# A change to a kernel

A Trainium2 kernel in Tile. Each change is traced through the code before it is run; then its result is given, and at the end why.

## The inputs

From the reference program:

~~~python
D_MODEL = 1024
BATCH = 1
SEQ = 1024
DEPTH = 1
CHUNK = 64
Q_BLOCK = 128
HEAD_DIM = 64
N_HEADS_SB = 8
N_HEADS_FOX = 8
D_SB = N_HEADS_SB * HEAD_DIM
D_FOX = N_HEADS_FOX * HEAD_DIM
N_BRANCH = 2
IN_SIZES = (D_SB, D_SB, D_SB, D_SB,
            D_FOX, D_FOX, D_FOX, D_FOX,
            N_HEADS_FOX,
            N_BRANCH * D_MODEL)
D_IN = sum(IN_SIZES)
EPS = 1e-6
NEG_BIG = -1e30
kernel_name = "hybrid_stickbreaking_fox_gated_block"
_drawn_inputs = setup_inputs
def setup_inputs(seed: int = 0) -> dict:
    key = jax.random.key(seed)
    ks = jax.random.split(key, 12)
    f32 = jnp.float32
    d = D_MODEL
    x = jax.random.normal(ks[0], (BATCH, SEQ, d), f32)
    c = jax.random.normal(ks[1], (BATCH, d), f32)
    w_ada = jax.random.normal(ks[2], (DEPTH, d, 3 * d), f32) * (0.5 * d ** -0.5)
    b_ada = 0.02 * jax.random.normal(ks[3], (DEPTH, 3 * d), f32)
    norm_g = 1.0 + 0.02 * jax.random.normal(ks[4], (DEPTH, d), f32)
    w_in = jax.random.normal(ks[5], (DEPTH, d, D_IN), f32) * d ** -0.5
    b_forget = jax.random.uniform(ks[6], (DEPTH, N_HEADS_FOX), f32, 1.0, 4.0)
    w_o_sb = jax.random.normal(ks[7], (DEPTH, D_SB, d), f32) * D_SB ** -0.5
    w_o_fox = jax.random.normal(ks[8], (DEPTH, D_FOX, d), f32) * D_FOX ** -0.5
    b_gate = 0.02 * jax.random.normal(ks[9], (DEPTH, N_BRANCH * d), f32)
    w_out = jax.random.normal(ks[10], (DEPTH, d, d), f32) * d ** -0.5
    final_g = 1.0 + 0.02 * jax.random.normal(ks[11], (d,), f32)
    return {"x": x, "c": c, "w_ada": w_ada, "b_ada": b_ada, "norm_g": norm_g,
            "w_in": w_in, "b_forget": b_forget, "w_o_sb": w_o_sb, "w_o_fox": w_o_fox,
            "b_gate": b_gate, "w_out": w_out, "final_g": final_g}
def setup_inputs(seed=0):
    import zlib
    import numpy as np
    out = dict(_drawn_inputs(seed))
    spreads = {}
    factors = {'b_ada': 3.693, 'norm_g': 6.929, 'b_gate': 8.0, 'final_g': 2.826}
    for name, (base, spread) in spreads.items():
        noise = np.random.default_rng([zlib.crc32(name.encode()), seed]).standard_normal(out[name].shape)
        drawn = base * np.exp(spread * noise) if base else spread * noise
        out[name] = __import__('jax').numpy.asarray(drawn.astype(out[name].dtype))
    for name, factor in factors.items():
        out[name] = (out[name] * factor).astype(out[name].dtype)
    return out
~~~

## The kernel

This version passes the check below.

~~~python
from contextlib import ExitStack
import concourse.bass as bass
import concourse.tile as tile
from concourse import mybir
from concourse.masks import make_identity
from concourse._compat import with_exitstack
F32 = mybir.dt.float32
F32R = mybir.dt.float32r
AF = mybir.ActivationFunctionType
ALU = mybir.AluOpType
PSUM = bass.MemoryType.PSUM
DRAM = bass.MemoryType.DRAM
P = 128
S = 1024
D = 1024
HD = 64
KB = D // P
TB = S // P
NEG_BIG = -1e30
EPS = 1e-6
QA, KA, VA, ZA, QB, KBCOL, VB, ZB = (512 * i for i in range(8))
FCOL = 4096
GCOL = 4104
VDEFER = 4
GACT = 0
PVLAG = 2
SBLAG = 1
WB, WG, GOFF = 1.0, 1.0, 0.2
MW = (0.15, 0.2, 0.3, 0.35)
@with_exitstack
def tile_hybrid_block(ctx, tc, x, c, w_ada, b_ada, norm_g, w_in, b_forget,
                      w_o_sb, w_o_fox, b_gate, w_out, final_g, out):
    nc = tc.nc
    x2 = x[0]
    out2 = out[0]
    wada = w_ada[0]
    win = w_in[0].rearrange("(kb p) n -> p kb n", p=P)
    wout = w_out[0]
    const = ctx.enter_context(tc.tile_pool(name="const", bufs=1))
    ps_z = ctx.enter_context(tc.tile_pool(name="ps_z", bufs=3, space=PSUM))
    ps_acc = ctx.enter_context(tc.tile_pool(name="ps_acc", bufs=2, space=PSUM))
    ps_tp = ctx.enter_context(tc.tile_pool(name="ps_tp", bufs=2, space=PSUM))
    ps_pv = ctx.enter_context(tc.tile_pool(name="ps_pv", bufs=1, space=PSUM))
    dram = ctx.enter_context(tc.tile_pool(name="dram", bufs=1, space=DRAM))
    gd = [dram.tile([P, S], F32, name=f"gd{i}") for i in range(16)]
    yd = [dram.tile([P, S], F32, name=f"yd{i}") for i in range(8)]
    fd = dram.tile([8, S], F32, name="fd")
    gated = dram.tile([1, D], F32, name="gated")
    nc.scalar.preload_act_table_set("natural_log_exp_and_others")
    def z_tile():
        return ps_z.tile([P, 512], F32, name="z", tag="z")
    def tp_tile():
        return ps_tp.tile([P, 512], F32, name="tp", tag="tp")
    ident = const.tile([P, P], F32, name="ident")
    make_identity(nc, ident)
    ones = const.tile([P, 1], F32, name="ones")
    nc.vector.memset(ones, 1.0)
    rows = const.tile([56, P], F32, name="rows")
    nc.sync.dma_start(rows[0:8, :], c[0].rearrange("(j p) -> j p", p=P))
    nc.sync.dma_start(rows[8:24, :], b_ada[0, 0:2048].rearrange("(j p) -> j p", p=P))
    nc.sync.dma_start(rows[24:32, :], norm_g[0].rearrange("(j p) -> j p", p=P))
    nc.sync.dma_start(rows[32:48, :], b_gate[0].rearrange("(j p) -> j p", p=P))
    bfg = const.tile([8, 1], F32, name="bfg")
    nc.sync.dma_start(bfg, b_forget[0].rearrange("(h o) -> h o", o=1))
    cols = const.tile([P, 48], F32, name="cols")
    pt = tp_tile()
    nc.tensor.transpose(pt[:, :48], rows[:48, :], ident[:48, :48])
    nc.vector.tensor_copy(cols, pt[:, :48])
    cT = cols[:, 0:8]
    b_shift, b_scale = cols[:, 8:16], cols[:, 16:24]
    gT = cols[:, 24:32]
    bg = cols[:, 32:48]
    nbg = const.tile([P, KB], F32, name="nbg")
    nc.vector.tensor_scalar(nbg, bg[:, 0:KB], -1.0, None, ALU.mult)
    amul = const.tile([P, KB], F32, name="amul")
    ashf = const.tile([P, KB], F32, name="ashf")
    hpool = ctx.enter_context(tc.tile_pool(name="hpool", bufs=16))
    wpool = ctx.enter_context(tc.tile_pool(name="wpool", bufs=2))
    def h_tile(dt, name):
        return hpool.tile([P, S], dt, name=name, tag="h")
    hhi = [h_tile(F32R, "hhi") for k in range(KB)]
    hlo = [h_tile(F32R, "hlo") for k in range(KB)]
    def load_raw(src, shape, name="wraw"):
        raw = wpool.tile(shape, F32, name=name, tag="wraw", bufs=3)
        nc.sync.dma_start(raw, src)
        return raw
    def split(hi, lo, raw, pool=False):
        nc.scalar.copy(hi, raw)
        (nc.gpsimd if pool else nc.vector).tensor_sub(lo, raw, hi)
        return hi, lo
    def load_w(src, shape, pool=False):
        raw = load_raw(src, shape)
        whi = wpool.tile(shape, F32R, name="whi", tag="whi")
        wlo = wpool.tile(shape, F32R, name="wlo", tag="wlo")
        return split(whi, wlo, raw, pool)
    def wcol(col0):
        return win[:, :, col0:col0 + P]
    WSH = [P, KB, P]
    def mm3(ps, w, x, first, last):
        nc.tensor.matmul(ps, w[0], x[0], start=first, stop=False)
        nc.tensor.matmul(ps, w[0], x[1], start=False, stop=False)
        nc.tensor.matmul(ps, w[1], x[0], start=False, stop=last)
    def proj_mm(ps, w, hf, k, first, last):
        t = slice(hf * 512, hf * 512 + 512)
        mm3(ps, (w[0][:, k, :], w[1][:, k, :]), (hhi[k][:, t], hlo[k][:, t]), first, last)
    def newton_rsqrt(pool, r, a, n=1):
        u = pool.tile([P, n], F32, name="nwt", tag="nwt", bufs=2)
        nc.vector.tensor_mul(u, r, r)
        nc.vector.tensor_mul(u, u, a)
        nc.vector.tensor_scalar(u, u, -0.5, 1.5, ALU.mult, ALU.add)
        nc.vector.tensor_mul(r, r, u)
    with tc.tile_pool(name="start", bufs=1) as sp:
        xt = []
        for t in range(TB):
            xx = sp.tile([P, D], F32, name=f"x{t}")
            nc.sync.dma_start(xx, x2[t * P:(t + 1) * P, :])
            xt.append(xx)
        adas = {}
        def load_ada(k):
            ada = sp.tile([P, KB, 2, P], F32, name="ada", tag="ada", bufs=4)
            for j in range(2):
                nc.sync.dma_start(
                    ada[:, :, j, :],
                    wada[:, j * D + k * P: j * D + (k + 1) * P].rearrange("(q p) n -> p q n", p=P))
            adas[k] = ada
        raws = []
        for k, col in enumerate((QA, KA, VA)):
            raws.append(load_raw(wcol(col), WSH))
            load_ada(k)
        xnT = sp.tile([P, KB, S], F32, name="xnT")
        for t0, t1 in ((0, 3), (3, 6), (6, 8)):
            n = t1 - t0
            ssum = sp.tile([P, n], F32, name="ssum", tag="ssum", bufs=2)
            for t in range(t0, t1):
                sq = sp.tile([P, D], mybir.dt.bfloat16, name="sq")
                nc.scalar.activation(sq, xt[t], AF.Square, accum_out=ssum[:, t - t0:t - t0 + 1])
            inv = sp.tile([P, n], F32, name="inv", tag="inv", bufs=2)
            nc.vector.tensor_scalar(ssum, ssum, 1.0 / D, EPS, ALU.mult, ALU.add)
            nc.scalar.activation(inv, ssum, AF.Ln)
            nc.scalar.activation(inv, inv, AF.Exp, scale=-0.5)
            newton_rsqrt(sp, inv, ssum, n)
            for t in range(t0, t1):
                nc.vector.tensor_scalar(xt[t], xt[t], inv[:, t - t0:t - t0 + 1], None, ALU.mult)
                for b, copy in ((0, nc.vector.tensor_copy), (1, nc.scalar.copy)):
                    pt = z_tile()
                    for k in range(4):
                        kk = 4 * b + k
                        nc.tensor.transpose(pt[:, k * P:(k + 1) * P], xt[t][:, kk * P:(kk + 1) * P], ident)
                    copy(xnT[:, 4 * b:4 * b + 4, t * P:(t + 1) * P], pt.rearrange("p (a b) -> p a b", a=4))
        first_w = []
        for i, raw in enumerate(raws):
            pool, nm = (wpool, ("whi", "wlo")) if i < 2 else (sp, ("vhi", "vlo"))
            first_w.append(split(pool.tile(WSH, F32R, name=nm[0]), pool.tile(WSH, F32R, name=nm[1]), raw, True))
        def modulate(k):
            if k not in adas:
                load_ada(k)
            ada = adas[k]
            am = sp.tile([P, 2, 2, P], F32, name="am", tag="am", bufs=2)
            for q in range(KB):
                o = am[:, q % 2]
                if q < 2:
                    nc.vector.tensor_scalar(o, ada[:, q], cT[:, q:q + 1], None, ALU.mult)
                else:
                    nc.vector.scalar_tensor_tensor(o, ada[:, q], cT[:, q:q + 1], o, ALU.mult, ALU.add)
            pm = ps_pv.tile([P, 512], F32, name="pv", tag="pv")
            for j in range(2):
                for i in range(2):
                    nc.tensor.matmul(pm[:, j:j + 1], am[:, i, j, :], ones, start=i == 0, stop=i == 1)
            nc.vector.tensor_add(ashf[:, k:k + 1], pm[:, 0:1], b_shift[:, k:k + 1])
            nc.vector.tensor_add(amul[:, k:k + 1], pm[:, 1:2], b_scale[:, k:k + 1])
            nc.vector.scalar_tensor_tensor(amul[:, k:k + 1], amul[:, k:k + 1], 1.0, gT[:, k:k + 1],
                                           ALU.add, ALU.mult)
            h32 = xnT[:, k, :]
            nc.scalar.activation(h32, h32, AF.Identity, bias=ashf[:, k:k + 1], scale=amul[:, k:k + 1])
            split(hhi[k], hlo[k], h32, pool=True)
        accs = [[z_tile(), z_tile()], [z_tile(), tp_tile()],
                [ps_acc.tile([P, 512], F32, name="acc", tag="acc") for _ in range(2)]]
        for k in range(2):
            modulate(k)
        for k in range(KB):
            if k + 2 < KB:
                modulate(k + 2)
            for w, a in zip(first_w, accs):
                for hf in range(2):
                    proj_mm(a[hf], w, hf, k, k == 0, k == KB - 1)
    class Unit:
        def __init__(self, gen, load=None):
            self.gen, self.load = gen, load
        def preload(self):
            if self.load is not None:
                self.load()
                self.load = None
    class Filler:
        def __init__(self):
            self.units, self.debt, self.last, self.later = [], 0.0, None, []
        def defer(self, steps, fn):
            self.later.append([steps, fn])
        def flush(self):
            while self.later:
                self.later.pop(0)[1]()
        def run(self, steps):
            self.debt += steps
            while self.units and self.debt >= 0.5 and self.last is not False:
                u = self.units[0]
                u.preload()
                for v in self.units[1:3]:
                    if v.load is not None:
                        v.preload()
                        break
                if next(u.gen, None) is None:
                    self.units.pop(0)
                    if u is self.last:
                        self.last = False
                else:
                    self.debt -= 1.0
                    for d in self.later:
                        d[0] -= 1
                    while self.later and self.later[0][0] <= 0:
                        self.later.pop(0)[1]()
        def finish(self, unit):
            if unit in self.units:
                self.debt = 0.0
            while unit in self.units:
                self.run(1.0)
            self.flush()
    filler = Filler()
    at = ctx.enter_context(tc.tile_pool(name="attn", bufs=1, reuse_waits="tile"))
    qs, ks, kx, vv, fb = {}, {}, {}, {}, {}
    def split_rows(dst, src, r, t, scale):
        own, oth = slice(r, r + HD), slice(HD - r, P - r)
        if scale == 1.0:
            nc.scalar.copy(dst[own, t], src[own, :])
            nc.vector.tensor_sub(dst[oth, t], src[own, :], dst[own, t])
        else:
            nc.scalar.activation(dst[own, t], src[own, :], AF.Copy, scale=scale)
            nc.vector.scalar_tensor_tensor(dst[oth, t], src[own, :], scale, dst[own, t],
                                           ALU.mult, ALU.subtract)
    def evac_q(p, hf, ps):
        t = slice(hf * 512, hf * 512 + 512)
        for j in range(2):
            if hf == 0:
                qs[p, j] = at.tile([P, S], F32R, name="qs", tag="qs", bufs=3)
            split_rows(qs[p, j], ps, j * HD, t, HD ** -0.5)
    def evac_k(p, hf, ps):
        t = slice(hf * 512, hf * 512 + 512)
        for j in range(2):
            if hf == 0:
                ks[p, j] = at.tile([P, S], F32R, name="ks", tag="ks", bufs=3)
                kx[p, j] = at.tile([P, S], F32R, name="kx", tag="kx", bufs=3)
            split_rows(ks[p, j], ps, j * HD, t, 1.0)
            nc.gpsimd.dma_start(kx[p, j][0:HD, t], ks[p, j][HD:P, t])
            nc.gpsimd.dma_start(kx[p, j][HD:P, t], ks[p, j][0:HD, t])
    def evac_v(p, hf, ps):
        if hf == 0:
            vv[p] = at.tile([P, TB, 2, P], F32R, name="vv", tag="vv", bufs=2)
        vt = at.tile([P, 512], F32, name="vt", tag="vt", bufs=1)
        nc.scalar.copy(vt, ps)
        def turn():
            pt = tp_tile()
            for j in range(4):
                nc.tensor.transpose(pt[:, j * P:(j + 1) * P], vt[:, j * P:(j + 1) * P], ident)
            src = pt.rearrange("p (a b d) -> p a b d", a=4, b=2)
            dst = vv[p][:, hf * 4:hf * 4 + 4]
            split(dst[:, :, :, 0:HD], dst[:, :, :, HD:P], src)
        filler.defer(VDEFER, turn)
    stg = [None]
    def sigmoid(o, z, b=0.0, nb=0.0):
        nc.scalar.activation(o, z, AF.Abs, bias=b)
        nc.scalar.activation(o, o, AF.Exp, scale=-1.0)
        nc.scalar.activation(o, o, AF.Ln, bias=1.0)
        nc.vector.scalar_tensor_tensor(o, z, nb, o, ALU.min, ALU.subtract)
        nc.scalar.activation(o, o, AF.Exp, bias=b)
    zs, zunit = {}, {}
    def evac_z(p, hf, ps):
        t = slice(hf * 512, hf * 512 + 512)
        if hf == 0:
            zs[p] = at.tile([P, S], F32, name="zs", tag="zs" if p < 7 else "stg", bufs=1)
        o = zs[p][:, t]
        sigmoid(o, ps)
        nc.vector.tensor_mul(o, ps, o)
    def evac_g(j, hf, ps):
        t = slice(hf * 512, hf * 512 + 512)
        if hf == 0:
            stg[0] = at.tile([P, S], F32, name="stg", tag="stg", bufs=1)
        o = stg[0][:, t]
        if j < 8:
            sigmoid(o, ps, bg[:, j:j + 1], nbg[:, j:j + 1])
        else:
            (nc.scalar.copy if GACT else nc.vector.tensor_copy)(o, ps)
        if hf == 1:
            nc.sync.dma_start(gd[j], stg[0])
    def acc_tile():
        return ps_acc.tile([P, 512], F32, name="acc", tag="acc")
    def proj(col0, evac, arg):
        box = []
        def unit(hf):
            ps = acc_tile()
            for k in range(KB):
                proj_mm(ps, box[0], hf, k, k == 0, k == KB - 1)
                yield 1
            evac(arg, hf, ps)
        return [Unit(unit(0), lambda: box.append(load_w(wcol(col0), WSH))), Unit(unit(1))]
    def qcol(p):
        return (QA if p < 4 else QB) + (p % 4) * P
    def proj_qk(p):
        return proj(qcol(p), evac_q, p) + proj(qcol(p) + 512, evac_k, p)
    def proj_v(p):
        return proj(qcol(p) + 1024, evac_v, p)
    def proj_z(p):
        return proj(qcol(p) + 1536, evac_z, p)
    def proj_g(j):
        return proj(GCOL + j * P, evac_g, j)
    def forget_gates():
        fraw = at.tile([P, KB, 8], F32, name="fraw", tag="y2t", bufs=2)
        nc.sync.dma_start(fraw, win[:, :, FCOL:FCOL + 8])
        wf = at.tile([P, KB, 40], F32R, name="wf", tag="pw", bufs=6)
        nc.vector.memset(wf.bitcast(F32), 0.0)
        split(wf[:, :, 0:8], wf[:, :, 32:40], fraw)
        fl = at.tile([8, S], F32, name="fl", tag="fb", bufs=2)
        for hf in range(2):
            t = slice(hf * 512, hf * 512 + 512)
            ps = acc_tile()
            for k in range(KB):
                nc.tensor.matmul(ps[:40], wf[:, k, :], hhi[k][:, t], start=k == 0, stop=False)
                nc.tensor.matmul(ps[:40], wf[:, k, :], hlo[k][:, t], start=False, stop=k == KB - 1)
            f0 = at.tile([8, 512], F32, name="f0", tag="vt", bufs=1)
            nc.scalar.activation(f0, ps[32:40, :], AF.Identity, bias=bfg)
            nc.vector.tensor_add(fl[:, t], ps[0:8, :], f0)
        fa = at.tile([8, S], F32, name="fa", tag="fb", bufs=2)
        nc.scalar.activation(fa, fl, AF.Abs)
        nc.scalar.activation(fa, fa, AF.Exp, scale=-1.0)
        nc.scalar.activation(fa, fa, AF.Ln, bias=1.0)
        nc.vector.scalar_tensor_tensor(fa, fl, 0.0, fa, ALU.min, ALU.subtract)
        nc.vector.tensor_tensor_scan(fl, fa, fa, 0.0, ALU.add, ALU.bypass)
        nc.vector.tensor_scalar(fl, fl, -1.0, None, ALU.mult)
        nc.sync.dma_start(fd, fl)
    def residual_gate():
        acc = at.tile([P, D], F32, name="gacc", tag="fb", bufs=2)
        for k in range(KB):
            ar = load_raw(wada[k * P:(k + 1) * P, 2 * D:3 * D], [P, D])
            if k == 0:
                nc.vector.tensor_scalar(acc, ar, cT[:, 0:1], None, ALU.mult)
            else:
                nc.vector.scalar_tensor_tensor(acc, ar, cT[:, k:k + 1], acc, ALU.mult, ALU.add)
        row = at.tile([1, D], F32, name="grow", tag="fb", bufs=2)
        nc.sync.dma_start(row, b_ada[0:1, 2 * D:3 * D])
        for hf in range(2):
            t = slice(hf * 512, hf * 512 + 512)
            ps = acc_tile()
            nc.tensor.matmul(ps[:1], ones, acc[:, t], start=True, stop=True)
            nc.vector.tensor_add(row[:, t], ps[:1], row[:, t])
        nc.sync.dma_start(gated, row)
    def chunks(i):
        n = (i + 1) * P
        return [(0, n)] if n <= 512 else [(n // 2, n), (0, n // 2)]
    def scores(p, j, i, c0, c1):
        z = z_tile()
        tq = slice(i * P, (i + 1) * P)
        s = slice(c0, max(c1, 256))
        o = z[:, :s.stop - c0]
        nc.tensor.matmul(o, qs[p, j][:, tq], ks[p, j][:, s], start=True, stop=False)
        nc.tensor.matmul(o, qs[p, j][:, tq], kx[p, j][:, s], start=False, stop=True)
        return z[:, :c1 - c0]
    def block_sb(p, j, i):
        n = (i + 1) * P
        dg = slice(i * P, n)
        Lf = at.tile([P, S], F32, name="pw", tag="pw", bufs=6)
        carry = [0.0]
        def front(c0, c1):
            z = scores(p, j, i, c0, c1)
            L = Lf[:, c0:c1]
            nc.scalar.activation(L, z, AF.Abs)
            nc.scalar.activation(L, L, AF.Exp, scale=-1.0)
            nc.scalar.activation(L, L, AF.Ln, bias=1.0)
            nc.vector.scalar_tensor_tensor(L, z, 0.0, L, ALU.max, ALU.add)
            if c1 == n:
                nc.gpsimd.affine_select(Lf[:, dg], Lf[:, dg], [[-1, P]], ALU.is_gt, 0.0,
                                        base=0, channel_multiplier=1)
            return z
        def back(z, c0, c1):
            L = Lf[:, c0:c1]
            nc.vector.tensor_tensor_scan(L[:, ::-1], L[:, ::-1], L[:, ::-1], carry[0], ALU.add, ALU.bypass)
            if c0 > 0:
                carry[0] = at.tile([P, 1], F32, name="cry", tag="mx", bufs=4)
                nc.vector.tensor_copy(carry[0], L[:, 0:1])
            if c1 == n:
                nc.gpsimd.affine_select(Lf[:, dg], Lf[:, dg], [[-1, P]], ALU.is_gt, -NEG_BIG,
                                        base=0, channel_multiplier=1)
            nc.vector.tensor_tensor(L, z, L, ALU.subtract)
            nc.scalar.activation(L, L, AF.Exp)
        return Lf, [(front, back, c) for c in chunks(i)]
    last_exp = [None]
    def block_fox(p, j, i):
        n = (i + 1) * P
        dg = slice(i * P, n)
        F = fb[p, j]
        L = at.tile([P, S], F32, name="pw", tag="pw", bufs=6)
        cs = chunks(i)
        mx = at.tile([P, 2], F32, name="mx", tag="mx", bufs=4)
        def front(c0, c1):
            if c1 == n:
                nc.gpsimd.affine_select(F[:, dg], F[:, dg], [[-1, P]], ALU.is_ge, NEG_BIG,
                                        base=0, channel_multiplier=1)
            z = scores(p, j, i, c0, c1)
            x = cs.index((c0, c1))
            nc.vector.tensor_tensor_reduce(L[:, c0:c1], z, F[:, c0:c1], 1.0, -3.0e38, ALU.add, ALU.max,
                                           mx[:, x:x + 1])
        def back(z, c0, c1):
            if (c0, c1) != cs[-1]:
                return
            m = mx[:, 0:1]
            if len(cs) == 1:
                nc.vector.tensor_scalar(m, m, -1.0, None, ALU.mult)
            else:
                nc.vector.tensor_scalar(m, m, mx[:, 1:2], -1.0, ALU.max, ALU.mult)
            sm = at.tile([P, 1], F32, name="sm", tag="sm", bufs=4)
            last_exp[0] = nc.scalar.activation(L[:, :n], L[:, :n], AF.Exp, bias=m, accum_out=sm)
            nc.vector.reciprocal(sm, sm)
            nc.vector.tensor_scalar(L[:, :n], L[:, :n], sm, None, ALU.mult)
        return L, [(front, back, c) for c in cs]
    def pv(p, j, m, w0, w1):
        rows_ = slice(j * HD, (j + 1) * HD)
        tcol = slice(m * 256, (m + 1) * 256)
        ready, y2 = [], [None]
        def turn(g):
            pt = tp_tile()
            hl = at.tile([P, 2, 512], F32R, name="pt", tag="pt", bufs=4)
            hi, lo = hl[:, 0, :], hl[:, 1, :]
            s0 = 2 * g * P
            if g < m:
                for b in range(2):
                    for a, w in enumerate((w0, w1)):
                        nc.tensor.transpose(pt[:, (2 * b + a) * P:(2 * b + a + 1) * P],
                                            w[:, s0 + b * P:s0 + (b + 1) * P], ident)
                live = slice(0, 512)
                off = (0, 256)
            else:
                nc.gpsimd.memset(hl[:, :, 0:P].bitcast(F32), 0.0)
                nc.tensor.transpose(pt[:, P:2 * P], w1[:, s0 + P:s0 + 2 * P], ident)
                nc.tensor.transpose(pt[:, 2 * P:3 * P], w0[:, s0:s0 + P], ident)
                nc.tensor.transpose(pt[:, 3 * P:4 * P], w1[:, s0:s0 + P], ident)
                live = slice(P, 512)
                off = (256, 0)
            split(hi[:, live], lo[:, live], pt[:, live])
            ready.append((g, hi, lo, off))
        def product():
            g, hi, lo, off = ready.pop(0)
            if y2[0] is None:
                y2[0] = ps_pv.tile([P, 512], F32, name="pv", tag="pv")[:, :256]
            for b in range(2):
                v = vv[p][:, 2 * g + b, j, :]
                r = slice(off[b], off[b] + 256)
                nc.tensor.matmul(y2[0], v, hi[:, r], start=g == 0 and b == 0, stop=False)
                nc.tensor.matmul(y2[0], v, lo[:, r], start=False, stop=g == m and b == 1)
        for g in range(m + 1):
            turn(g)
            yield 1
            if len(ready) > PVLAG:
                product()
        while ready:
            if PVLAG:
                yield 1
            product()
        filler.finish(zunit[p])
        tmp = at.tile([HD, 256], F32, name="y2t", tag="y2t", bufs=2)
        nc.scalar.copy(tmp, y2[0][HD:P, :])
        yt = at.tile([P, 256], F32, name="yT", tag="yT", bufs=2)[rows_, :]
        nc.vector.tensor_add(yt, y2[0][0:HD, :], tmp)
        nc.gpsimd.tensor_mul(yt, yt, zs[p][rows_, tcol])
        if p < 7:
            nc.sync.dma_start(yd[p][rows_, tcol], yt)
        else:
            split(yg[7][0][rows_, tcol], yg[7][1][rows_, tcol], yt)
    def forget_rows(p, j):
        h = (p - 4) * 2 + j
        fb[p, j] = at.tile([P, S], F32, name="fb", tag="fb", bufs=2)
        nc.sync.dma_start(fb[p, j], fd[h:h + 1, :].to_broadcast((P, S)))
    prev = [None]
    def weave(rows_stages, pvg, steps):
        evs = []
        lagged = []
        for f, b, c in rows_stages:
            evs.append((c[1] - c[0], f, c, None))
            lagged.append((b, c))
        order = []
        zt = {}
        def mk_f(x):
            f, b, c = rows_stages[x]
            def go():
                zt[x] = f(*c)
            return go
        def mk_b(x):
            f, b, c = rows_stages[x]
            return lambda: b(zt[x], *c)
        n = len(rows_stages)
        for x in range(n + SBLAG):
            if x < n:
                c = rows_stages[x][2]
                order.append((c[1] - c[0], mk_f(x)))
            if x >= SBLAG:
                c = rows_stages[x - SBLAG][2]
                order.append((c[1] - c[0], mk_b(x - SBLAG)))
        def pull():
            next(pvg, None)
        total_cols = sum(w for w, _ in order)
        groups = NG[0]
        seq = []
        acc = 0.0
        done = 0
        for w, fn in order:
            acc += w
            seq.append((w * WB, fn))
            while groups and done < groups and acc >= (done + 1 - GOFF) * total_cols / groups:
                seq.append((256 * WG, pull))
                done += 1
        while done < groups:
            seq.append((256 * WG, pull))
            done += 1
        tw = sum(w for w, _ in seq)
        for w, fn in seq:
            fn()
            filler.run(steps * w / tw)
        if pvg is not None:
            for _ in pvg:
                pass
    NG = [0]
    def attention(p, j, steps, between=None):
        block = block_sb if p < 4 else block_fox
        for m in range(3, -1, -1):
            w1, s1 = block(p, j, 2 * m + 1)
            w0, s0 = block(p, j, 2 * m)
            if prev[0] is not None:
                pvg = pv(*prev[0])
                NG[0] = prev[0][2] + 1 + (1 if PVLAG else 0)
            else:
                pvg, NG[0] = iter(()), 0
            weave(s1 + s0, pvg, steps * MW[m])
            prev[0] = (p, j, m, w0, w1)
            if m == 3 and between is not None:
                between()
    def attention_end(steps):
        NG[0] = 0
        for _ in pv(*prev[0]):
            filler.run(steps)
    yg, mA, merged = {}, [], []
    def gate_branch(p, hi, lo):
        yg[p] = split(hi, lo, load_raw(yd[p], [P, S]), p % 2 == 1)
    def gate_a():
        for p in range(4):
            gate_branch(p, h_tile(F32R, "yah"), h_tile(F32R, "yal"))
        for n in range(8):
            g = h_tile(F32, "mA")
            nc.sync.dma_start(g, gd[n])
            mA.append(g)
    def gate_b4():
        yg[7] = (at.tile([P, S], F32R, name="y7h", tag="ks", bufs=3),
                 at.tile([P, S], F32R, name="y7l", tag="kx", bufs=3))
        t = at.tile([P, 2, S], F32R, name="y4", tag="vv", bufs=2)
        gate_branch(4, t[:, 0, :], t[:, 1, :])
    def gate_b(p):
        gate_branch(p, at.tile([P, S], F32R, name="ybh", tag="ks", bufs=3),
                    at.tile([P, S], F32R, name="ybl", tag="kx", bufs=3))
    wo = [w_o_sb[0].rearrange("(kb p) n -> p kb n", p=P), w_o_fox[0].rearrange("(kb p) n -> p kb n", p=P)]
    def out_mm(ps, w, n, br, t):
        for k in range(4):
            y = yg[br * 4 + k]
            c0 = slice((n % 2) * P, (n % 2) * P + P)
            mm3(ps, (w[0][:, k, c0], w[1][:, k, c0]), (y[0][:, t], y[1][:, t]), k == 0, k == 3)
            yield 1
    def wo_load(br, n):
        return load_w(wo[br][:, :, n * P:(n + 2) * P], [P, 4, 2 * P])
    def out_a():
        box = []
        def unit(n, hf):
            t = slice(hf * 512, hf * 512 + 512)
            ps = acc_tile()
            yield from out_mm(ps, box[n // 2], n, 0, t)
            nc.vector.tensor_mul(mA[n][:, t], ps, mA[n][:, t])
        def load(n):
            return lambda: box.append(wo_load(0, n))
        return [Unit(unit(n, hf), load(n) if hf == 0 and n % 2 == 0 else None) for n in range(8) for hf in range(2)]
    MTAGS = [("pw", 6)] * 6 + [("pt", 4)] * 4 + [("qs", 3)] * 3 + [("fb", 2)] * 2 + [("stg", 1)]
    wsp = []
    def load_wout():
        k = len(wsp)
        raw = load_raw(wout[k * P:(k + 1) * P, :], [P, D])
        wsp.append(split(h_tile(F32R, "woh"), h_tile(F32R, "wol"), raw))
    wnext = [None]
    def out_b():
        for n in range(8):
            if n % 2 == 0:
                w = wnext[0]
                if n < 6:
                    wnext[0] = wo_load(1, n + 2)
            g = load_raw(gd[8 + n], [P, S])
            with tc.issue_after(last_exp[0].ins):
                nc.scalar.activation(g, g, AF.Sigmoid, bias=bg[:, 8 + n:9 + n])
            hl = []
            for i in range(2):
                tag, nb = MTAGS[2 * n + i]
                hl.append(at.tile([P, S], F32R, name="mrg", tag=tag, bufs=nb))
            for hf in range(2):
                t = slice(hf * 512, hf * 512 + 512)
                ps = z_tile()
                for _ in out_mm(ps, w, n, 1, t):
                    pass
                nc.vector.tensor_mul(g[:, t], ps, g[:, t])
                nc.gpsimd.tensor_add(mA[n][:, t], mA[n][:, t], g[:, t])
                split(hl[0][:, t], hl[1][:, t], mA[n][:, t])
            merged.append(hl)
            for _ in range((1, 1, 1, 1, 1, 0, 1, 2)[n]):
                load_wout()
    for hf in range(2):
        evac_q(0, hf, accs[0][hf])
        evac_k(0, hf, accs[1][hf])
        evac_v(0, hf, accs[2][hf])
    def once(fn, *a):
        def gen():
            fn(*a)
            return
            yield
        return Unit(gen())
    gs = [proj_g(j) for j in list(range(8, 16)) + list(range(8))]
    shares = [(2, 1), (1, 1), (1, 1), (1, 1), (2, 1), (2, 0), (2, 0)]
    plan = {}
    for p in range(7):
        n0, n1 = shares[p]
        zp = proj_z(p)
        zunit[p] = zp[1]
        a = zp + proj_v(p + 1) if p == 0 else gs.pop(0) + zp + proj_v(p + 1)
        b = proj_qk(p + 1)
        for _ in range(n0 - (p > 0)):
            a += gs.pop(0)
        for _ in range(n1):
            b += gs.pop(0)
        if p == 2:
            a.append(once(forget_gates))
        if p == 3:
            a.append(once(residual_gate))
        if p == 6:
            b += proj_z(7)
            zunit[7] = b[-1]
        plan[p, 0], plan[p, 1] = a, b
    assert not gs
    tail_a = out_a()
    for key in sorted(plan):
        filler.units += plan[key]
    for p in range(7):
        for j in range(2):
            if (p, j) >= (3, 1):
                forget_rows(p + j, 1 - j)
            filler.last = plan[p, j][-1]
            attention(p, j, 8 * len(plan[p, j]))
            filler.finish(plan[p, j][-1])
            filler.last = None
    gate_a()
    filler.units += tail_a
    forget_rows(7, 1)
    attention(7, 0, 26, gate_b4)
    filler.units.append(once(gate_b, 5))
    attention(7, 1, 26)
    attention_end(2)
    gate_b(6)
    wnext[0] = wo_load(1, 0)
    filler.run(1000)
    filler.flush()
    out_b()
    gf = at.tile([P, 2, D], F32, name="gf", tag="vv", bufs=2)
    gate, fg = gf[:, 0, :], gf[:, 1, :]
    nc.sync.dma_start(gate, gated.to_broadcast((P, D)))
    nc.sync.dma_start(fg, final_g.rearrange("(o n) -> o n", o=1).to_broadcast((P, D)))
    for t in range(TB):
        tt = slice(t * P, (t + 1) * P)
        xr = load_raw(x2[tt, :], [P, D])
        r = wpool.tile([P, D], F32, name="r", tag="whi")
        sq = wpool.tile([P, D], F32, name="sq", tag="wlo")
        ss = at.tile([P, 2], F32, name="ss", tag="mx", bufs=4)
        for hf in range(2):
            n = slice(hf * 512, hf * 512 + 512)
            ps = z_tile()
            for k in range(KB):
                mm3(ps, (merged[k][0][:, tt], merged[k][1][:, tt]), (wsp[k][0][:, n], wsp[k][1][:, n]),
                    k == 0, k == KB - 1)
            nc.vector.tensor_mul(r[:, n], ps, gate[:, n])
            nc.vector.tensor_add(r[:, n], r[:, n], xr[:, n])
            nc.scalar.activation(sq[:, n], r[:, n], AF.Square, accum_out=ss[:, hf:hf + 1])
        ms = at.tile([P, 1], F32, name="ms", tag="sm", bufs=4)
        nc.vector.tensor_add(ms, ss[:, 0:1], ss[:, 1:2])
        nc.vector.tensor_scalar(ms, ms, 1.0 / D, EPS, ALU.mult, ALU.add)
        inv = at.tile([P, 1], F32, name="inv", tag="sm", bufs=4)
        nc.scalar.activation(inv, ms, AF.Sqrt)
        nc.vector.reciprocal(inv, inv)
        newton_rsqrt(at, inv, ms)
        for hf in range(2):
            n = slice(hf * 512, hf * 512 + 512)
            nc.vector.scalar_tensor_tensor(r[:, n], r[:, n], inv, fg[:, n], ALU.mult, ALU.mult)
            nc.sync.dma_start(out2[tt, n], r[:, n])
_INS = ['x', 'c', 'w_ada', 'b_ada', 'norm_g', 'w_in', 'b_forget', 'w_o_sb', 'w_o_fox', 'b_gate', 'w_out', 'final_g']
_OUTS = [((1, 1024, 1024), 'float32')]
def kernel(**inputs):
    import numpy as _np
    import concourse.bacc as _bacc
    import concourse.tile as _tile
    from concourse import mybir as _mybir
    from concourse.bass_utils import run_bass_kernel_spmd as _run
    nc = _bacc.Bacc("TRN2", target_bir_lowering=False, num_devices=1)
    arrays, args = {}, []
    for name in _INS:
        a = _np.ascontiguousarray(inputs[name])
        arrays[f"in_{name}_dram"] = a
        args.append(nc.dram_tensor(f"in_{name}_dram", a.shape, _mybir.dt.from_np(a.dtype), kind="ExternalInput").ap())
    for i, (shape, dtype) in enumerate(_OUTS):
        dt = _mybir.dt.from_np(_np.dtype(dtype))
        args.append(nc.dram_tensor(f"out_{i}_dram", shape, dt, kind="ExternalOutput").ap())
    with _tile.TileContext(nc) as tc:
        tile_hybrid_block(tc, *args)
    r = _run(nc, [arrays], core_ids=[0])
    got = tuple(r.results[0][f"out_{i}_dram"] for i in range(len(_OUTS)))
    return got[0]
~~~

## The check

Each version is built for the chip and then run in the instruction-level simulator with its race detector on. The run must end, and the outputs must be finite and agree with the reference within bounds. A version can fail by a data race, a semaphore race, a deadlock, NaN or inf, wrong values, a read of memory that it has not written, or a refusal by the build. The simulator fills memory that was never written with NaN and refuses most reads of bytes that still belong to an earlier tile. Tile gives a tile its slot at its first write; tiles of one tag take their slots in the order in which the code first writes them, while other ready work may be reordered; a deadlock over slots is found when the kernel is built.

## Change 1, to the kernel above

~~~diff
--- before.py
+++ after.py
@@ -43,6 +43,7 @@
     ps_pv = ctx.enter_context(tc.tile_pool(name="ps_pv", bufs=1, space=PSUM))
     dram = ctx.enter_context(tc.tile_pool(name="dram", bufs=1, space=DRAM))
     gd = [dram.tile([P, S], F32, name=f"gd{i}") for i in range(16)]
+    zd = [dram.tile([P, S], F32, name=f"zd{i}") for i in range(8)]
     yd = [dram.tile([P, S], F32, name=f"yd{i}") for i in range(8)]
     fd = dram.tile([8, S], F32, name="fd")
     gated = dram.tile([1, D], F32, name="gated")
@@ -253,7 +254,7 @@
     def evac_v(p, hf, ps):
         if hf == 0:
             vv[p] = at.tile([P, TB, 2, P], F32R, name="vv", tag="vv", bufs=2)
-        vt = at.tile([P, 512], F32, name="vt", tag="vt", bufs=1)
+        vt = at.tile([P, 512], F32, name="vt", tag="vt", bufs=2)
         nc.scalar.copy(vt, ps)
         def turn():
             pt = tp_tile()
@@ -263,32 +264,27 @@
             dst = vv[p][:, hf * 4:hf * 4 + 4]
             split(dst[:, :, :, 0:HD], dst[:, :, :, HD:P], src)
         filler.defer(VDEFER, turn)
-    stg = [None]
     def sigmoid(o, z, b=0.0, nb=0.0):
         nc.scalar.activation(o, z, AF.Abs, bias=b)
         nc.scalar.activation(o, o, AF.Exp, scale=-1.0)
         nc.scalar.activation(o, o, AF.Ln, bias=1.0)
         nc.vector.scalar_tensor_tensor(o, z, nb, o, ALU.min, ALU.subtract)
         nc.scalar.activation(o, o, AF.Exp, bias=b)
-    zs, zunit = {}, {}
+    zunit = {}
+    def stage():
+        return at.tile([P, 512], F32, name="stg", tag="stg", bufs=2)
     def evac_z(p, hf, ps):
-        t = slice(hf * 512, hf * 512 + 512)
-        if hf == 0:
-            zs[p] = at.tile([P, S], F32, name="zs", tag="zs" if p < 7 else "stg", bufs=1)
-        o = zs[p][:, t]
+        o = stage()
         sigmoid(o, ps)
         nc.vector.tensor_mul(o, ps, o)
+        nc.sync.dma_start(zd[p][:, hf * 512:hf * 512 + 512], o)
     def evac_g(j, hf, ps):
-        t = slice(hf * 512, hf * 512 + 512)
-        if hf == 0:
-            stg[0] = at.tile([P, S], F32, name="stg", tag="stg", bufs=1)
-        o = stg[0][:, t]
+        o = stage()
         if j < 8:
             sigmoid(o, ps, bg[:, j:j + 1], nbg[:, j:j + 1])
         else:
             (nc.scalar.copy if GACT else nc.vector.tensor_copy)(o, ps)
-        if hf == 1:
-            nc.sync.dma_start(gd[j], stg[0])
+        nc.sync.dma_start(gd[j][:, hf * 512:hf * 512 + 512], o)
     def acc_tile():
         return ps_acc.tile([P, 512], F32, name="acc", tag="acc")
     def proj(col0, evac, arg):
@@ -323,7 +319,7 @@
             for k in range(KB):
                 nc.tensor.matmul(ps[:40], wf[:, k, :], hhi[k][:, t], start=k == 0, stop=False)
                 nc.tensor.matmul(ps[:40], wf[:, k, :], hlo[k][:, t], start=False, stop=k == KB - 1)
-            f0 = at.tile([8, 512], F32, name="f0", tag="vt", bufs=1)
+            f0 = at.tile([8, 512], F32, name="f0", tag="vt", bufs=2)
             nc.scalar.activation(f0, ps[32:40, :], AF.Identity, bias=bfg)
             nc.vector.tensor_add(fl[:, t], ps[0:8, :], f0)
         fa = at.tile([8, S], F32, name="fa", tag="fb", bufs=2)
@@ -422,6 +418,9 @@
         rows_ = slice(j * HD, (j + 1) * HD)
         tcol = slice(m * 256, (m + 1) * 256)
         ready, y2 = [], [None]
+        filler.finish(zunit[p])
+        zt = at.tile([P, 256], F32, name="zt", tag="zt", bufs=2)[rows_, :]
+        nc.sync.dma_start(zt, zd[p][rows_, tcol])
         def turn(g):
             pt = tp_tile()
             hl = at.tile([P, 2, 512], F32R, name="pt", tag="pt", bufs=4)
@@ -461,12 +460,11 @@
             if PVLAG:
                 yield 1
             product()
-        filler.finish(zunit[p])
         tmp = at.tile([HD, 256], F32, name="y2t", tag="y2t", bufs=2)
         nc.scalar.copy(tmp, y2[0][HD:P, :])
         yt = at.tile([P, 256], F32, name="yT", tag="yT", bufs=2)[rows_, :]
         nc.vector.tensor_add(yt, y2[0][0:HD, :], tmp)
-        nc.gpsimd.tensor_mul(yt, yt, zs[p][rows_, tcol])
+        nc.gpsimd.tensor_mul(yt, yt, zt)
         if p < 7:
             nc.sync.dma_start(yd[p][rows_, tcol], yt)
         else:
@@ -579,7 +577,7 @@
         def load(n):
             return lambda: box.append(wo_load(0, n))
         return [Unit(unit(n, hf), load(n) if hf == 0 and n % 2 == 0 else None) for n in range(8) for hf in range(2)]
-    MTAGS = [("pw", 6)] * 6 + [("pt", 4)] * 4 + [("qs", 3)] * 3 + [("fb", 2)] * 2 + [("stg", 1)]
+    MTAGS = [("pw", 6)] * 6 + [("pt", 4)] * 4 + [("qs", 3)] * 3 + [("fb", 2)] * 2
     wsp = []
     def load_wout():
         k = len(wsp)
@@ -597,8 +595,12 @@
                 nc.scalar.activation(g, g, AF.Sigmoid, bias=bg[:, 8 + n:9 + n])
             hl = []
             for i in range(2):
-                tag, nb = MTAGS[2 * n + i]
-                hl.append(at.tile([P, S], F32R, name="mrg", tag=tag, bufs=nb))
+                if 2 * n + i < len(MTAGS):
+                    tag, nb = MTAGS[2 * n + i]
+                    m = at.tile([P, S], F32R, name="mrg", tag=tag, bufs=nb)
+                    hl.append([m[:, 0:512], m[:, 512:S]])
+                else:
+                    hl.append([at.tile([P, 512], F32R, name="mrg", tag="stg", bufs=2) for _ in range(2)])
             for hf in range(2):
                 t = slice(hf * 512, hf * 512 + 512)
                 ps = z_tile()
@@ -606,7 +608,7 @@
                     pass
                 nc.vector.tensor_mul(g[:, t], ps, g[:, t])
                 nc.gpsimd.tensor_add(mA[n][:, t], mA[n][:, t], g[:, t])
-                split(hl[0][:, t], hl[1][:, t], mA[n][:, t])
+                split(hl[0][hf], hl[1][hf], mA[n][:, t])
             merged.append(hl)
             for _ in range((1, 1, 1, 1, 1, 0, 1, 2)[n]):
                 load_wout()
@@ -621,15 +623,18 @@
             yield
         return Unit(gen())
     gs = [proj_g(j) for j in list(range(8, 16)) + list(range(8))]
-    shares = [(2, 1), (1, 1), (1, 1), (1, 1), (2, 1), (2, 0), (2, 0)]
+    shares = [(1, 0), (2, 0), (2, 1), (2, 1), (2, 0), (2, 0), (2, 1)]
     plan = {}
     for p in range(7):
         n0, n1 = shares[p]
-        zp = proj_z(p)
-        zunit[p] = zp[1]
-        a = zp + proj_v(p + 1) if p == 0 else gs.pop(0) + zp + proj_v(p + 1)
-        b = proj_qk(p + 1)
-        for _ in range(n0 - (p > 0)):
+        a = proj_v(p + 1)
+        if p == 0:
+            z0 = proj_z(0)
+            zunit[0] = z0[1]
+            a = z0 + a
+        b = proj_qk(p + 1) + proj_z(p + 1)
+        zunit[p + 1] = b[-1]
+        for _ in range(n0):
             a += gs.pop(0)
         for _ in range(n1):
             b += gs.pop(0)
@@ -637,9 +642,6 @@
             a.append(once(forget_gates))
         if p == 3:
             a.append(once(residual_gate))
-        if p == 6:
-            b += proj_z(7)
-            zunit[7] = b[-1]
         plan[p, 0], plan[p, 1] = a, b
     assert not gs
     tail_a = out_a()
@@ -671,6 +673,7 @@
     nc.sync.dma_start(fg, final_g.rearrange("(o n) -> o n", o=1).to_broadcast((P, D)))
     for t in range(TB):
         tt = slice(t * P, (t + 1) * P)
+        th = slice(t % 4 * P, t % 4 * P + P)
         xr = load_raw(x2[tt, :], [P, D])
         r = wpool.tile([P, D], F32, name="r", tag="whi")
         sq = wpool.tile([P, D], F32, name="sq", tag="wlo")
@@ -679,7 +682,7 @@
             n = slice(hf * 512, hf * 512 + 512)
             ps = z_tile()
             for k in range(KB):
-                mm3(ps, (merged[k][0][:, tt], merged[k][1][:, tt]), (wsp[k][0][:, n], wsp[k][1][:, n]),
+                mm3(ps, [m[t // 4][:, th] for m in merged[k]], (wsp[k][0][:, n], wsp[k][1][:, n]),
                     k == 0, k == KB - 1)
             nc.vector.tensor_mul(r[:, n], ps, gate[:, n])
             nc.vector.tensor_add(r[:, n], r[:, n], xr[:, n])
~~~

### Trace

1. The diff, in order:
   - `zd`: eight DRAM tiles [128,1024].
   - Tag `vt` (in `evac_v` and `f0`): bufs 1 to 2.
   - `zs` is removed. `evac_z` and `evac_g` now write half-width `stage()` tiles, tag `stg`, [P,512], bufs 2. Each half is stored to `zd[p]` or `gd[j]`.
   - `pv`: `filler.finish(zunit[p])` moves to the start, and a `zt` tile [P,256] (tag `zt`, bufs 2) is loaded from `zd`. The gpsimd product reads `zt`.
   - `MTAGS` loses its `stg` entry; index 15 becomes two half tiles of tag `stg`.
   - `split` takes `hl[i][hf]`; the final matmul takes `m[t // 4][:, th]`.
   - `shares` and the plan: `proj_v(p + 1)` now comes first in `plan[p, 0]` for p >= 1, and `proj_z(p + 1)` moves into `plan[p, 1]`.

2. SBUF per partition. Before: `zs` 4096 + `stg` 4096 + `vt` 2048 = 10240 bytes. After: `stg` 4096 + `zt` 2048 + `vt` 4096 = 10240 bytes. No growth; closed.

3. Is `zd[p]` written before `nc.sync.dma_start(zt, zd[p][rows_, tcol])`? `zunit[p+1]` is the last `proj_z` unit in `plan[p,1]`, and `filler.finish(plan[p, j][-1])` drains that plan before `attention(p+1,0)`. For p = 0, `z0` comes first in `plan[0,0]`; the first pv(0,0,3) is pulled in m=2 after 0.35*48 = 16.8 steps, and its `finish` would drain any rest. Each half is stored by `evac_z` before its unit is popped. Closed.

4. Operands. `zt` and `yt` are both sliced by `rows_`, so GpSimd sees equal start partitions, all in SBUF. Closed.

5. The last merge: `MTAGS` has 6+4+3+2 = 15 entries, so n=7, i=1 takes two `stg` tiles, and both slots are free once the stage DMAs are done. For t=5, `m[1]` and th = 128:256 address columns 640:768. Values agree. Gate counts: shares sum to 1+2+3+3+2+2+3 = 16, so `assert not gs` holds.

6. Does putting `proj_v` first meet the two `vv` slots? During `attention(p,0)`, `vv[p]` is live, and `vv[p-1]` is still to be read by pv(p-1,1,0), which is pulled in the m=3 weave. `vv[p+1]` must take the slot of `vv[p-1]`. So the write by `split(dst[:, :, :, 0:HD], ...)` waits for the `product()` of pv(p-1,1,0). Writing it earlier in the code is harmless by itself if that product can run without it. The product needs `hl`, made by `turn(0)` through a `tp` tile. Tag `tp` has 2 slots, first written in code order. The question is whether both `evac_v` turns precede that `turn(0)` in the code.

7. The m=3 weave. The chunks are 512, 512, 448, 448; order is f0, f1, b0, f2, b1, f3, b2, b3, total 3840 columns. pv with m=0 gives groups = 2. The first pull comes when acc >= 0.8*1920 = 1536, that is right after b0. tw = 3840+512 = 4352. With 48 steps, m=3 has 16.8, and each of f0, f1, b0 adds 16.8*512/4352 = 1.98. Thus 5.9 steps are added before the first pull. With 56 steps it is 6.9.

8. Carried debt. A projection unit costs 8 decrements; `once` units cost none yet add 8 to `8 * len(plan[p, j])`. `run` stops when `self.last` is False but still does `self.debt += steps`. `finish` zeroes the debt only if the unit is still queued.
   - (0,0): 6 units, 48 added, 48 used; the last pop needs debt 0.5, so `finish` sets 0 and runs 1.0. Debt 1.
   - (0,1), (1,0), (1,1): 6 units each, the last unit popped inside the weave. Debt stays 1.
   - (2,0): 2 + 4 + `once(forget_gates)` = 7 units, 56 added, 48 used. Debt 9.
   - (2,1): 8 units. Debt 9.
   - (3,0): 7 units with `once(residual_gate)`. Debt 17.
   - (3,1): 8 units. Debt 17.
   The `finish(zunit[p])` calls in pv find their unit already popped and reset nothing.

9. `attention(1,0)`: debt 1 + 5.9 before the first pull. `evac_v` hf=0 needs 8 steps, so pv's `turn(0)` is first. It holds its `tp` tile, and the product can proceed while the `vv[2]` write waits. No cycle.
   `attention(3,0)`: 9 + 6.9 = 15.9. The hf=0 turn (8 + `VDEFER` 4 = 12 steps) is before pv's `turn(0)`, but hf=1 evacuates only after 16 steps. One `tp` slot remains for pv. No cycle.

10. `attention(4,0)`, prev = (3,1,0), debt 17. After f0 the debt is 18.98. `run` takes 8 steps of `proj_v(5)`, calls `evac_v(5,0)`, and four steps later its `turn()` writes a `tp` tile and then `vv[5]`. At 16 steps `evac_v(5,1)` copies to the second `vt` buffer. The run goes on to the 19th step, leaving the second turn one step short. After f1, 1.98 more makes step 20, and the second `turn()` takes another `tp` tile. b0 follows, and only then does the first pull execute pv(3,1,0)'s `turn(0)`, which asks for the third `tp` tile.

11. The waits:
    - pv's `tp` tile needs a slot of one of the two `evac_v` turns.
    - Each of those is released only after its `split` into `vv[5]`.
    - `vv[5]` needs the slot of `vv[3]`, since the other holds `vv[4]`, live for `attention(4,*)`.
    - `vv[3]` is released after `nc.tensor.matmul(y2[0], v, hi[:, r], ...)` of pv(3,1,0).
    - That matmul reads `hl`, filled from pv's `tp` tile.
    Can reordering break it? The `tp` tiles are first written in code order, so pv's transpose cannot overtake the two turns. The second `vt` buffer does not help, since the block sits in `tp` and `vv`. The cycle is closed.

12. Did the former plan avoid it? There `proj_v` followed a gate and z projection: hf=0 would evacuate only after 40 steps, against 17 + 0.35*64 = 39.4 available in the whole of m=3. The product of pv(3,1,0) is drained at the end of that weave, so it came first. The move of `proj_v` is what closes the cycle.

13. Weighing: DRAM staging, merge tiles, space and values all close. The one fault is the cycle of step 11, which follows from the code order of first writes and does not depend on timing. The forecast is a deadlock over the `tp` and `vv` slots at the start of `attention(4,0)`, found at build.

Verdict before the run: it deadlocks (chance of passing: 6 in 100).

### Result

The version deadlocked.

~~~text
DeadlockException: Deadlock detected!
Tile fb_5689 (needed by I-5690, InstDMACopy from kernel.py::475) is waiting for a slot of tag 'fb' (without tag= or offset=, a tile's tag is its name) of pool 'attn' (bufs=2); all of that tag's slots are held by fb_4578, fb_5188.
Tile zt_5566 (needed by I-5567, InstDMACopy from kernel.py::423) is waiting for a slot of tag 'zt' (without tag= or offset=, a tile's tag is its name) of pool 'attn' (bufs=2); all of that tag's slots are held by zt_5308, zt_5426.
Tile vv_5232 (needed by I-5253, InstTensorCopy from kernel.py::89) is waiting for a slot of tag 'vv' (without tag= or offset=, a tile's tag is its name) of pool 'attn' (bufs=2); all of that tag's slots are held by vv_2909, vv_4062.
Tile tp_5310 (needed by I-5313, InstMatmult from kernel.py::438) is waiting for a slot of tag 'tp' (without tag= or offset=, a tile's tag is its name) of pool 'ps_tp' (bufs=2); all of that tag's slots are held by tp_5248, tp_5292.
Tile pw_5548 (needed by I-5558, InstCustomDveAnt from kernel.py::402) is waiting for a slot of tag 'pw' (without tag= or offset=, a tile's tag is its name) of pool 'attn' (bufs=6); all of that tag's slots are held by pw_5125, pw_5126, pw_5190, pw_5192, pw_5405, pw_5407.
Tile z_5652 (needed by I-5653, InstMatmult from kernel.py::357) is waiting for a slot of tag 'z' (without tag= or offset=, a tile's tag is its name) of pool 'ps_z' (bufs=3); all of that tag's slots are held by z_5555, z_5579, z_5635.
Tile qs_5736 (needed by I-5737, InstActivation from kernel.py::236) is waiting for a slot of tag 'qs' (without tag= or offset=, a tile's tag is its name) of pool 'attn' (bufs=3); all of that tag's slots are held by qs_4621, qs_4624, qs_5733.
Tile acc_5774 (needed by I-5775, InstMatmult from kernel.py::101) is waiting for a slot of tag 'acc' (without tag= or offset=, a tile's tag is its name) of pool 'ps_acc' (bufs=2); all of that tag's slots are held by acc_5708, acc_5739.
[cut]
~~~

## Trying a fix

Steps 10 and 11 found it: `tp_5310` is pv(3,1,0)'s, waiting on `tp_5248` and `tp_5292` of the two `evac_v` turns; these wait for `vv_5232`, whose slots `vv_2909` and `vv_4062` hold. One gate projection ahead of `proj_v(p + 1)` restores the order; the list is cut.

~~~diff
--- before.py
+++ after.py
@@ -633,7 +633,9 @@
             zunit[0] = z0[1]
             a = z0 + a
+        else:
+            a = gs.pop(0) + a
         b = proj_qk(p + 1) + proj_z(p + 1)
         zunit[p + 1] = b[-1]
-        for _ in range(n0):
+        for _ in range(n0 - (p > 0)):
             a += gs.pop(0)
         for _ in range(n1):
~~~

With a gate first, `evac_v` comes after 24 and 32 steps, while debt 17 plus 5.9 gives 22.9 before pv's first pull in (4,0), (5,0) and (6,0). So `turn(0)` precedes both turns, even with the `flush` that `finish(zunit[p])` makes. The gate count stays 16, and space is unchanged. The margin is about one step, but one turn ahead would still leave a `tp` slot. A later fault that the deadlock hid is the remaining risk. Chance of passing: 88 in 100.

The patched version passed the check.

The run confirms that the patched version builds and passes; it was not run on a chip. It does not test the counts of the forecast or each hunk alone. The patch cures the fault for the check and gives up `proj_v(p + 1)` standing first, also for p = 1 to 3, where the counts needed no move. Another place to mend is `8 * len(plan[p, j])`, which also counts the two `once` units and so builds up 16 of the debt of 17; that mend was not run.

## Why change 1 failed

Tile's rule, stated with the check, decides: tiles of one tag are first written in code order, so pv's transpose cannot pass the two turns. What protected these lines before the change were the gate and z units ahead of `proj_v`. There the first evacuation needs 40 steps and then a debt of 0.5, against 40.2 at the last `filler.run` of m=3. The weave then drains pv(3,1,0), so its product comes first in the code.

On a chip. The build stops while the instructions are being ordered, so no program exists and nothing reaches a chip.

The trace in hindsight. Step 11 decided it, resting on the counts of steps 7, 8 and 10. Step 12 has a false count: it gives the original plan the debt of the changed one. There `zunit[1]` lies in `plan[1, 0]`, and `filler.finish(zunit[p])` at the end of its pv for m=3, drained in the m=2 weave, finds it still queued (32.2 available, 32.5 needed), drops the debt of 0.2 and runs 1.0, so 17.8 is carried to `attention(4, 0)` and 17.8 + 22.4 = 40.2 is available, not 39.4. Its conclusion stands, because after 40 steps the remaining 0.2 is below the 0.5 that the evacuation needs. The other recounts hold: 1536 columns to the first pull, 4352 total, debts 1, 9 and 17, turns at 12 and 20. The ids support the place: `pw_5125` and `pw_5126` are adjacent, as `block_sb` allocates them, while `pw_5190` and `pw_5192` leave room for the `mx` tile of `block_fox`; so the last stick-breaking block meets the first forgetting block. The result settles the doubt of step 6. The `fb`, `zt`, `pw`, `z`, `qs` and `acc` waits are likely followers. Steps 2 to 5 raised no fault, and the patched version, which passed, keeps the lines that they examine except the loop over `n0`, with the gate total still 16.

To carry over. When projection units are reordered ahead of attention work, count the filler steps with the debt carried over, and check that the deferred turns cannot take every `tp` slot before the `pv` whose product frees the `vv` slot they wait for.
